# A change to a kernel

A Trainium2 kernel in raw Bass. Each change is traced through the code before it is run; then its result is given, and at the end why.

## The inputs

From the reference program:

~~~python
D_MODEL = 1024
BATCH = 1
SEQ = 256
DEPTH = 2
N_MEM = 256
HEAD_DIM = 64
EPS = 1e-6
MASK_VALUE = -1e9
LB_FLOOR = 1e-30
FOX_W = D_MODEL // 4
FOX_H = FOX_W // HEAD_DIM
FOX_BLOCK = 128
HG_W = D_MODEL // 4
HG_H = HG_W // HEAD_DIM
HG_K = HEAD_DIM
HG_V = HEAD_DIM
HG_CHUNK = 64
M2_W = D_MODEL // 2
M2_P = HEAD_DIM
M2_H = M2_W // M2_P
M2_G = 2
M2_N = 128
M2_CONV = 4
M2_CHUNK = 128
M2_CONV_CH = M2_W + 2 * M2_G * M2_N
D_MIX = FOX_W + HG_W + M2_W
IN_SPLITS = (FOX_W, FOX_W, FOX_W, FOX_H, HG_W, HG_W, HG_W, HG_W, M2_W, M2_CONV_CH, M2_H)
D_IN = 3 * FOX_W + FOX_H + 4 * HG_W + M2_W + M2_CONV_CH + M2_H
XA_H = 4
XA_D = D_MODEL // XA_H
D_FF = 128 * ((8 * D_MODEL // 3 + 127) // 128)
N_EXPERTS = 8
TOP_K = 2
MOE_BLOCK = 128
N_DENSE = (DEPTH + 1) // 2
N_MOE = DEPTH // 2
kernel_name = 'hybrid_fox_hgrn2_ssd_moe_trunk'
~~~

The reference program's inputs, by name, type and shape:

~~~text
x: float32 [1, 256, 1024]
mem: float32 [1, 256, 1024]
mix_norm_w: float32 [2, 1024]
w_in: float32 [2, 1024, 3340]
fox_f_bias: float32 [2, 4]
fox_norm_w: float32 [2, 256]
hg_lb_raw: float32 [2, 256]
hg_norm_w: float32 [2, 256]
m2_conv_w: float32 [2, 4, 1024]
m2_conv_b: float32 [2, 1024]
m2_dt_bias: float32 [2, 8]
m2_a_log: float32 [2, 8]
m2_d: float32 [2, 8]
m2_norm_w: float32 [2, 512]
w_out: float32 [2, 1024, 1024]
xa_norm_w: float32 [2, 1024]
xa_mem_norm_w: float32 [2, 1024]
xa_w_q: float32 [2, 1024, 1024]
xa_w_kv: float32 [2, 1024, 2048]
xa_w_o: float32 [2, 1024, 1024]
ffn_norm_w: float32 [2, 1024]
ffn_w1: float32 [1, 1024, 5632]
ffn_w2: float32 [1, 2816, 1024]
moe_router: float32 [1, 1024, 8]
moe_w1: float32 [1, 8, 1024, 5632]
moe_w2: float32 [1, 8, 2816, 1024]
final_norm_w: float32 [1024]
~~~

## The kernel

This version passes the check below. Parts that the changes do not touch are left out, as marked.

~~~python
from contextlib import ExitStack
import numpy as np
import concourse.bass as bass
from concourse import mybir
ALU = mybir.AluOpType
ACT = mybir.ActivationFunctionType
F32 = mybir.dt.float32
F32R = mybir.dt.float32r
U32 = mybir.dt.uint32
AX = mybir.AxisListType
P = 128
D = 1024
S = 256
NT = S // P
KT = D // P
DEPTH = 2
DFF = 2816
NF = DFF // P
NE = 8
DH = 64
FOX_H, HG_H, M2_H = 4, 4, 8
EPS = 1e-6
# ... lines 23 to 44 left out
LIGHT = P // 2
WHOLE = (4, 5, 6, 8, 9)
WHOLE2 = 3
def unit_chunks(u):
    return (2 * u, 2 * u + 1) if u < NF // 2 else (W1_CHUNKS + u - NF // 2,)
def turns():
# ... lines 51 to 64 stand in the diff
        ("z", "R"), ("xk0", "T"), ("xk1", "T"), ("xv0", "R"), ("out0", "R"), ("out1", "R"), ("xv1", "R"),
        ("xq0", "T"), ("xq1", "T"), ("xo0", "R"), ("xo1", "R"))
PIDX = {name: i for i, (name, _) in enumerate(PROJ)}
PAIRS = {"out0": "out1", "xo0": "xo1"}
CHUNKS = [(a, c) for name, _ in PROJ if name not in PAIRS.values()
# ... lines 70 to 77 left out
for _l in range(DEPTH):
    for _name, _w in _PER_LAYER:
        PCOL[_name, _l] = (_n, _n + _w)
        _n += _w
for _name, _w in (("lb_raw", 4), ("router", KT * NE), ("final_w", D)):
    PCOL[_name] = (_n, _n + _w)
    _n += _w
# ... lines 85 to 91 stand in the diff
NCONST = _n
def constants():
    r = np.arange(P)
    upto = (r[:, None] <= r[None, :]).astype(np.float32)
    one = np.ones((P, P), np.float32)
# ... lines 97 to 103 stand in the diff
    return np.concatenate([p.astype(np.float32) for p in parts], axis=1)
def level_masks():
    r = np.arange(P)
    masks = [r[:, None] == r[None, :]]
    for half in LEVELS:
        same = (r[:, None] // (2 * half)) == (r[None, :] // (2 * half))
        masks.append(same & ((r[:, None] // half) % 2 == 0) & ((r[None, :] // half) % 2 == 1))
    return np.stack(masks, axis=1).astype(np.uint32).reshape(P, -1)
def build(nc, x, mem, par, con, lvl, lin_w, ffn_w, out):
    groups = []
    for layer in range(DEPTH):
# ... lines 115 to 120 left out
    def evac_count(g):
        return sum(by_dve(q) == by_dve(g) for q in groups[:GI[g] + 1] if q[0] != "w1")
    def chunk0(layer, name=None):
# ... lines 124 to 131 left out
    with ExitStack() as ctx:
        def sb(name, shape, dt=F32):
            return ctx.enter_context(nc.sbuf_tensor(name, shape, dt))[:]
        def sem(name):
            return ctx.enter_context(nc.semaphore(name))
# ... lines 137 to 139 left out
        def over(name, at, n):
            return nc.alloc_sbuf_tensor_at(name, [P, n], F32R, offset=arena_at + 4 * at)[:]
# ... lines 142 to 149 left out
        xTh, xTl = sb("xTh", [P, KT, S], F32R), sb("xTl", [P, KT, S], F32R)
# ... lines 151 to 154 left out
        XG = P + LIGHT
# ... lines 156 to 179 left out
        def carve(at, *shape):
            n = int(np.prod(shape))
            assert at + n <= ARENA, at + n
            v = arena[:, at:at + n]
            if len(shape) == 1:
                return v
            names = "abcd"[:len(shape)]
            return v.rearrange(f"p ({' '.join(names)}) -> p {' '.join(names)}",
                               **{c: s for c, s in zip(names[1:], shape[1:])})
        def const(name):
            return consts[:, CCOL[name][0]:CCOL[name][1]]
        def par_(name, layer=None):
            a, b = PCOL[name if layer is None else (name, layer)]
            return params[:, a:b]
# ... lines 194 to 236 left out
        xnh, xnl = (over(name, at, NT * D).rearrange("p (t d) -> p t d", t=NT)
# ... lines 238 to 240 left out
        yHh, yHl = (over(name, at + (NF - D // P) * P, D) for name, at in (("yHh", 0), ("yHl", NF * P)))
# ... lines 242 to 244 left out
        lgated = carve(13056, 2, S)
        sel = over("sel", 13568, NT * 2 * P).rearrange("p (t s) -> p t s", t=NT)
# ... lines 247 to 255 stand in the diff
                          for name, at in (("lastLh", 0), ("lastLl", D)))
        squared = nc.alloc_sbuf_tensor_at("squared", [P, NT, D], F32, offset=mT_at + 4 * 2 * D)[:]
# ... lines 258 to 279 left out
        ssq = small_(20)
        rstd = small_(20)
        lg = small_(NT * NE).rearrange("p (t e) -> p t e", e=NE)
        top8 = small_(NT * 8).rearrange("p (t e) -> p t e", e=8)
        idx8 = small_(NT * 8).rearrange("p (t e) -> p t e", e=8)
        idxf = small_(NT * 8).rearrange("p (t e) -> p t e", e=8)
        gd = small_(NT)
# ... lines 287 to 305 left out
        pb = ctx.enter_context(nc.psum_tensor("pb", [P, 8, 512], F32))[:]
# ... lines 307 to 316 left out
        xn_ready = sem("xn_ready")
# ... lines 318 to 321 left out
        rows_ready = sem("rows_ready")
# ... lines 323 to 325 left out
        ss_ready = sem("ss_ready")
        rs_ready = sem("rs_ready")
        lin_act = sem("lin_act")
        lin_dve = sem("lin_dve")
# ... lines 330 to 383 left out
        g_ready = sem("g_ready")
        hT_hi = sem("hT_hi")
# ... lines 386 to 392 stand in the diff
        routed_ok = sem("routed_ok")
        x_loaded = [sem(f"x_loaded{i}") for i in range(XRING)]
# ... lines 395 to 419 left out
        last_hi = sem("last_hi")
        last_lo = sem("last_lo")
# ... lines 422 to 429 stand in the diff
        fin_ready = sem("fin_ready")
        fin_weighted = sem("fin_weighted")
# ... lines 432 to 457 left out
        def projected(eng, name, layer):
            eng.wait_ge(w_used, last_chunk(layer, name) + 1)
# ... lines 460 to 462 left out
        def rows_no(layer, what):
            i = ("mix", "mem", "heads", "m2", "xa", "ffn").index(what)
            return 6 * layer + i + (1 if layer and i else 0)
# ... lines 466 to 473 left out
        def _(sp):
            sp.dma_start(h[:, :, :], x.rearrange("b (t p) d -> p (b t) d", p=P)).then_inc(x_in, 16)
            early = CCOL["iota"][0]
            sp.dma_start(consts[:, 0:early], con[:, 0:early]).then_inc(first_in, 16)
            columns = PCOL["router"][0]
            sp.dma_start(params[:, 0:columns], par[:, 0:columns]).then_inc(first_in, 16)
            def load(n, src):
                if n >= RING:
                    sp.wait_ge(w_used, n - RING + 1)
                sp.dma_start(raw[:, n % RING, 0:width(n)], src[:, 0:width(n)]).then_inc(slot_loaded[n % RING], 16)
            for layer in range(DEPTH):
                for c in range(LIN_CHUNKS):
                    load(chunk0(layer, PROJ[0][0]) + c, lin_w[layer * LIN_CHUNKS + c])
                    if layer == 0 and c == RING + 3:
                        sp.dma_start(lmask[:, :, :].rearrange("p a b -> p (a b)"), lvl).then_inc(masks_in, 16)
                    if layer == 0 and c == RING - 1:
                        sp.dma_start(consts[:, early:], con[:, early:]).then_inc(tables_in, 16)
                        sp.dma_start(params[:, columns:], par[:, columns:]).then_inc(tables_in, 16)
# ... lines 492 to 494 left out
            sp.wait_ge(xa_o, 8)
            def load_experts(p):
                ids = {}
                for n, (kind, i, c) in enumerate(STREAM):
                    at = p * NSTREAM + n
                    if at >= XRING:
                        sp.wait_ge(w_used, MOE0 + at - XRING + 1)
# ... lines 502 to 508 stand in the diff
                        q = column(kind, i)
                        ids[kind, i] = sp.value_load(eid[0:1, q:q + 1].bitcast(U32), min_val=0, max_val=NE - 1)
                    e = ids.get((kind, i), 0)
                    slot = landed(p, n)[0]
                    sp.dma_start(xraw_slots[slot], ffn_w[1 + e, c]).then_inc(x_loaded[slot], 16)
            load_experts(0)
            sp.wait_ge(routed_ok, 1)
# ... lines 516 to 518 left out
            for t in range(NT):
                sp.wait_ge((fin_ready, fin_act)[t], 1)
                sp.dma_start(out.rearrange("b (t p) d -> p (b t) d", p=P)[:, t, :], xn[:, t, :]).then_inc(out_sent, 16)
            sp.wait_ge(out_sent, 16 * NT)
        @block.gpsimd
        def _(pool):
            pool.wait_ge(first_in, 32)
            roots = [0]
            def root(cols):
                pool.wait_ge(ss_ready, roots[0] + 1)
# ... lines 529 to 531 left out
                nc.gpsimd.tensor_tensor(rs, ss, const("minus_half")[:, 0:n].rearrange("p (t c) -> p t c", t=NT),
                                        ALU.pow).then_inc(rs_ready, 1)
            def root_rows():
                pool.wait_ge(ss_ready, roots[0] + 1)
                roots[0] += 1
                nc.gpsimd.tensor_tensor(rstd[:, 0:NT], ssq[:, 0:NT], const("minus_half")[:, 0:NT],
                                        ALU.pow).then_inc(rs_ready, 1)
# ... lines 539 to 564 left out
            def root_tile(t):
                pool.wait_ge(ss_ready, roots[0] + 1)
                roots[0] += 1
                nc.gpsimd.tensor_tensor(rstd[:, t:t + 1], ssq[:, t:t + 1], const("minus_half")[:, 0:1],
                                        ALU.pow).then_inc(rs_ready, 1)
# ... lines 570 to 586 left out
        def _(act):
# ... lines 588 to 599 left out
            def mean_square(src, by_dve=True):
                if by_dve:
                    squares[0] += 1
                    act.wait_ge(rows_ready, squares[0])
                squared_no[0] += 1
                nc.scalar.activation(sq[:, 1, :], src[:, 1, :], ACT.Square, scale=D ** -0.5,
                                     accum_out=ssq[:, 1:2]).then_inc(sq_act, 1)
            def square_tile(t, c=slice(0, D)):
                squares[0] += 1
                squared_no[0] += 1
                act.wait_ge(rows_ready, squares[0])
                nc.scalar.activation(xn[:, t, c], h[:, t, c], ACT.Square, scale=D ** -0.5,
                                     accum_out=ssq[:, t:t + 1]).then_inc(sq_act, 1)
            act.wait_ge(x_in, 16)
            mean_square(h, False)
            def scaled_unit(t, root):
                act.wait_ge(rs_ready, root)
                nc.scalar.activation(xn[:, t, 0:P], const("ident"), ACT.Copy, scale=rstd[:, t:t + 1]).then_inc(xn_act, 1)
# ... lines 618 to 634 left out
            def take(name, layer, *ops):
# ... lines 636 to 638 left out
                for dst, a, z, func, scale, one in ops:
                    src = pb[:, b:b + 2, a:z] if one is None else pb[:, b + one, a:z]
# ... lines 641 to 652 left out
            for layer in range(DEPTH):
# ... lines 654 to 672 left out
                    turn_out_tile(layer, "mix", mix_w, 1)
                split_to(gate0 + HRING)
                act.wait_ge(mem_in, 16 * (layer + 1))
# ... lines 676 to 683 stand in the diff
                act.wait_ge(xn_ready, rows_no(layer, "mem") + 1)
                for dst, odd, at in ((Qf, 0, 64), (Qf, 1, 0), (Kf, 0, 96), (Kf, 1, 32)):
                    rows = slice(at, at + 32)
                    unit = const("ident")[rows, at:at + 1].unsqueeze(2).to_broadcast([32, FOX_H // 2, S])
# ... lines 688 to 693 left out
                act.wait_ge(lin_act, evac_count(("hq_hf", layer)))
# ... lines 695 to 697 left out
                for one, dst, scale in ((0, Qf, DH ** -0.5), (1, Kf, 1.0)):
                    src = pb[:, bank("fq_fk", layer) + one, :].rearrange("p (a s) -> p a s", a=FOX_H // 2)
# ... lines 700 to 723 left out
                units = [const("units")[:, i:i + 1] for i in range(4)]
                sums = pb[:, 7, :].rearrange("p (r s) -> p r s", r=2)
                nc.scalar.activation(Qm, sums, ACT.Identity, scale=units[0], bias=units[1])
                nc.scalar.activation(Km, sums, ACT.Identity, scale=units[2], bias=units[3]).then_inc(m2_rows, 1)
# ... lines 728 to 735 left out
                def last_tap(i):
                    cw, cb = par_("conv_w", layer), par_("conv_b", layer)
                    act.wait_ge(lin_act, evac_count((f"xbc{i}", layer)))
# ... lines 739 to 831 left out
                split_to(last_chunk(layer, "xo1") + 1)
                if layer == DEPTH - 1:
                    nc.scalar.activation(rank_before, const("before"), ACT.Copy)
# ... lines 835 to 840 stand in the diff
                    turn_out_tile(layer, "ffn", par_("ffn_w", layer), t)
                after("xo1", layer)
                if layer == 0:
                    for j in range(NF // 2):
# ... lines 845 to 847 left out
                        nc.scalar.activation(silu[:, j % 2, :, :], pb[:, b:b + 2, 0:S], ACT.Silu).then_inc(silu_ready, 1)
                        act.wait_ge(g_ready, j + 1)
# ... lines 850 to 862 stand in the diff
            def experts(p):
                w = par_("ffn_w", 1)
                done = [HRING if p == 0 else HOMES]
                def splits_through(n):
                    while done[0] < NSPLIT and (done[0] < HOMES or SPLIT[done[0] - HOMES] <= n):
                        split_high(p, done[0])
                        done[0] += 1
                def first_hi_of(kind):
                    for r in (range(4) if kind == "H" else (4,)):
                        act.wait_ge(first_gathered, 5 * p + r + 1)
                        for k in (range(2 * r, 2 * r + 2) if kind == "H" else range(KT)):
                            if kind == "H":
                                src = pb[:, 4 + r, (k % 2) * P:(k % 2 + 1) * P]
# ... lines 876 to 882 left out
                def gathered_hi(i, phase):
                    for b in range(2):
                        act.wait_ge(gathered, (p * (PAIRS_E - 1) + i - 1) * 4 + 2 * phase + b + 1)
                        for x in range(2):
                            k = 4 * phase + 2 * b + x
                            src = pb[:, 3 * b, x * XG:(x + 1) * XG]
# ... lines 889 to 915 left out
                for a, (full, light) in enumerate(turns()):
# ... lines 917 to 924 left out
                    if full:
                        if u < NF // 2:
                            act.wait_ge(w_used, unit_end(p, "H", i, u))
# ... lines 928 to 930 left out
                        if u == UNITS - 1:
                            act.wait_ge(selT_ready, nth(p, i))
                            act.wait_ge(w_used, unit_end(p, "H", i, u))
# ... lines 934 to 959 left out
                nc.scalar.activation(lastLh[:, 512:D], pb[:, 5, :], ACT.Copy, scale=gs[:, 1:2]).then_inc(last_hi, 1)
# ... lines 961 to 976 left out
            act.wait_ge(rs_ready, 8 * DEPTH)
            nc.scalar.activation(xn[:, 1, :], xn[:, 1, :], ACT.Copy, scale=rstd[:, 1:2]).then_inc(fin_act, 1)
        @block.tensor
        def _(pe):
            ident = const("ident")
            upto, after, before, ones = const("upto"), const("after"), const("before"), const("ones")
# ... lines 983 to 987 left out
            def turn(no, rows, parts=range(4)):
                pe.wait_ge(xn_ready, rows + 1)
# ... lines 990 to 996 left out
            def turn_tile(layer, what, t):
                for b in range(4):
                    if what == "mix" and t and b >= 2:
                        pe.wait_ge(xT_lo, turn_no(layer, what) + b - 1)
                    for i in range(2):
                        k = 2 * b + i
# ... lines 1003 to 1008 stand in the diff
                nc.tensor.matmul(o, lh, rl, start=False, stop=False)
                return nc.tensor.matmul(o, ll, rh, start=False, stop=last)
            def parts(n):
                return whi[:, n % HRING, 0:width(n)], wlo[:, n % RING, 0:width(n)]
            def columns_ready(layer, what, k, t=0):
                count = 2 * (k // 2) + 2 if what == "ffn" else 4 * t + k // 2 + 1
                pe.wait_ge(xT_lo, turn_no(layer, what) + count)
# ... lines 1016 to 1029 left out
            def project(name, layer, act_in, chunks=(0, 1), norm=None):
                g = GI[name, layer]
                prev = groups[g - 2]
                if 0 in chunks and g >= 2 and prev[0] != "w1":
                    pe.wait_ge(lin_dve if by_dve(prev) else lin_act, evac_count(prev))
# ... lines 1035 to 1059 left out
            for layer in range(DEPTH):
# ... lines 1061 to 1063 left out
                else:
                    pe.wait_ge(xn_ready, rows_no(layer, "mix") + 1)
# ... lines 1066 to 1068 left out
                    pe.wait_ge(xn_ready, rows_no(layer, "mix") + 2)
# ... lines 1070 to 1086 left out
                pe.wait_ge(lin_act, evac_count(("fq_fk", layer)))
# ... lines 1088 to 1093 left out
                    nc.tensor.matmul(b[:, 0:P], ident, const("neg"), start=False, stop=True)
                    nc.tensor.matmul(b[:, P:3 * P], Qf[:, hd, P:S], Kf[:, hd, :], start=True, stop=False)
                    mm = nc.tensor.matmul(b[:, 2 * P:3 * P], ident, const("neg"), start=False, stop=True)
# ... lines 1097 to 1108 left out
                    nc.tensor.matmul(o[:, 0:P], Wm[:, 0, rnd, :], const("after"), start=True, stop=True)
# ... lines 1110 to 1209 left out
                def attend(hd):
                    if hd % 2:
                        pe.wait_ge(lin_act, evac_count((f"xq{hd // 2}", layer)))
# ... lines 1213 to 1249 left out
                project("xo0", layer, X, (0,))
                project("xo1", layer, X, (0,))
                pe.wait_ge(xa_ol, 2 * layer + 2)
# ... lines 1253 to 1259 stand in the diff
                turn_tile(layer, "ffn", 1)
                if layer == 0:
# ... lines 1262 to 1298 left out
                    second_product(W2_CHUNKS - 2, 1)
                    second_product(W2_CHUNKS - 1, 1)
# ... lines 1301 to 1319 stand in the diff
            nc.tensor.matmul(pb[:, 2, NE:2 * NE], rank_ones, routed_r[:, 0, :], start=True, stop=False)
            nc.tensor.matmul(pb[:, 2, NE:2 * NE], rank_before, routed_r[:, 1, :], start=False,
# ... lines 1322 to 1324 left out
                             stop=True).then_inc(rt_rank, 1)
            def experts(p):
# ... lines 1327 to 1332 stand in the diff
                            o, s, at = pb[:, 3, k * LIGHT:(k + 1) * LIGHT], slice(P, XG), KT
                        for t in range(NT):
                            for i, part in enumerate((xnh, xnl)):
# ... lines 1336 to 1391 left out
                def first_product(kind, i, j):
# ... lines 1393 to 1403 left out
                    for c in range(2):
                        if j == 0:
                            if i == 0:
                                pe.wait_ge(first_lo, 5 * p + (2 * c + 2 if kind == "H" else 5))
# ... lines 1408 to 1410 left out
                        for kk in range(KT // 2):
                            k = c * (KT // 2) + kk
                            first, last = k == 0, k == KT - 1
# ... lines 1414 to 1423 left out
                def second_product(kind, i, c, halves=range(2)):
# ... lines 1425 to 1437 left out
                    for k in range(2):
                        f = 2 * c + k
                        first, last = f == 0, f == NF - 1
# ... lines 1441 to 1464 left out
                def turn_light(i, j):
# ... lines 1466 to 1468 left out
                    for f in range(2):
                        mm = nc.tensor.transpose(pb[:, 7, f * LIGHT:(f + 1) * LIGHT],
                                                 lgated[0:LIGHT, j % 2, f * P:(f + 1) * P], ident[0:LIGHT, 0:LIGHT])
                    mm.then_inc(lhid_turned, 1)
                def last_bank(half, t):
# ... lines 1474 to 1480 stand in the diff
                        i, u = full
                        if u < NF // 2:
                            first_product("H", i, u)
                        else:
                            second_product("H", i, u - NF // 2).then_inc(w_used, 1)
# ... lines 1486 to 1537 left out
        def _(dve):
            chain, split = [0], [0]
            V = nc.vector
            def link(ins):
                chain[0] += 1
                ins.then_inc(dve_c, 1)
                dve.wait_ge(dve_c, chain[0])
            def split_to(n):
                while split[0] <= min(n, MOE0 - 1):
# ... lines 1547 to 1549 left out
                    V.tensor_tensor(wlo[:, m % RING, c], raw[:, m % RING, c], whi[:, m % HRING, c].bitcast(F32),
                                    ALU.subtract).then_inc(lo_ready, 1)
# ... lines 1552 to 1554 left out
            norms, squares = [0], [0]
            def root():
                norms[0] += 1
                dve.wait_ge(rs_ready, norms[0])
# ... lines 1559 to 1590 left out
            def square_tile1(c, at):
                link(V.scalar_tensor_tensor(out=xn[:, 1, c], in0=h[:, 1, c], scalar=1.0 / D, in1=h[:, 1, c],
                                            op0=ALU.mult, op1=ALU.mult, accum_out=ssq[:, at:at + 1]))
            def squares_of_tile():
                squares[0] += 1
                dve.wait_ge(sq_act, squares[0])
            def scaled_unit(t):
                root()
                V.tensor_scalar(xn[:, t, 0:P], const("ident"), rstd[:, t:t + 1], None, ALU.mult).then_inc(xn_ready, 1)
            def bc(ap, n):
                return ap.unsqueeze(2).to_broadcast([P, ap.shape[1], n])
            def split_low(p, i):
                n = SPLIT[i]
                slot = landed(p, n)[0]
                dve.wait_ge(hi_ready, split_no(p, n) + 1)
                V.tensor_tensor(xlo_slots[slot], xraw_slots[slot], high_home(p, n).bitcast(F32),
                                ALU.subtract).then_inc(lo_ready, 1)
            def add_rows(name, layer, half):
                projected(dve, name, layer)
                b = bank(name, layer)
                for t in (1, 0):
                    hh = h[:, t, half * 512:(half + 1) * 512]
                    V.tensor_tensor(hh, hh, pb[:, b + t, :], ALU.add).then_inc(lin_dve if t == 0 else (
# ... lines 1614 to 1625 left out
            ins.then_inc(xn_ready, 1)
            for layer in range(DEPTH):
# ... lines 1628 to 1645 left out
                else:
# ... lines 1647 to 1649 left out
                    V.tensor_scalar(ssq[:, 1:2], ssq[:, 1:2], EPS, None, ALU.add).then_inc(ss_ready, 1)
                    turn_out_tile(layer, "mix", mix_w, 0, range(2, 4))
                    scaled_unit(1)
                    turn_out_tile(layer, "mix", mix_w, 1)
                split_to(gate0 + HRING)
                dve.wait_ge(mem_in, 16 * (layer + 1))
# ... lines 1656 to 1664 stand in the diff
                    V.memset(Kl, 0.0)
                after("gate_small", layer)
                dve.wait_ge(lin_act, evac_count(("gate_small", layer)))
# ... lines 1668 to 1676 left out
                def convolve(half):
                    dve.wait_ge(lin_act, evac_count((f"xbc{half}", layer)))
# ... lines 1679 to 1838 left out
                V.tensor_tensor(xn[:, :, 256:512], xn[:, :, 256:512], gate, ALU.mult).then_inc(xn_ready, 1)
# ... lines 1840 to 1849 left out
                V.tensor_scalar(ss[:, :, 8:10], ss[:, :, 8:10], 1.0 / 256, EPS, ALU.mult, ALU.add).then_inc(ss_ready, 1)
# ... lines 1851 to 1855 left out
                ins.then_inc(xn_ready, 1)
# ... lines 1857 to 1863 left out
                dve.wait_ge(lin_dve, evac_count(("out1", layer)))
# ... lines 1865 to 1874 left out
                def softmax_scale(hd):
# ... lines 1876 to 1878 left out
                    V.tensor_tensor(Px[:, c, :], Px[:, c, :], bc(rinv[:, c], S), ALU.mult).then_inc(xa_pn, 1)
# ... lines 1880 to 1882 left out
                def outputs_lo(i):
                    dve.wait_ge(xa_oh, 2 * layer + i + 1)
                    V.tensor_tensor(xTl[:, 4 * i:4 * i + 4, :].rearrange("p (b a) s -> p b (a s)", a=2),
                                    pb[:, 4 + 2 * i:6 + 2 * i, :],
                                    xTh[:, 4 * i:4 * i + 4, :].rearrange("p (b a) s -> p b (a s)", a=2).bitcast(F32),
                                    ALU.subtract).then_inc(xa_ol, 1)
# ... lines 1889 to 1905 left out
                if layer == DEPTH - 1:
                    V.memset(keys, -1.0)
                    split_low(0, 0)
                def add_tile(t, half):
                    hh = h[:, t, half * 512:(half + 1) * 512]
                    return V.tensor_tensor(hh, hh, pb[:, bank(f"xo{half}", layer) + t, :], ALU.add)
# ... lines 1912 to 1917 stand in the diff
                square_tile1(slice(0, 512), 2)
                squares_of_tile()
                V.tensor_scalar(ssq[:, 0:1], ssq[:, 0:1], EPS, None, ALU.add).then_inc(ss_ready, 1)
                norms[0] += 1
                projected(dve, "xo1", layer)
                add_tile(1, 1).then_inc(lin_dve, 1)
                dve.wait_ge(lin_dve, evac_count(("xo1", layer)))
                square_tile1(slice(512, D), 3)
                V.scalar_tensor_tensor(out=ssq[:, 1:2], in0=ssq[:, 2:3], scalar=EPS, in1=ssq[:, 3:4], op0=ALU.add,
                                       op1=ALU.add).then_inc(ss_ready, 1)
                turn_out_tile(layer, "ffn", par_("ffn_w", layer), 0, range(1))
                scaled_unit(1)
                for b in range(4):
                    turn_out_tile(layer, "ffn", par_("ffn_w", layer), 1, (b,))
                    if b < 3:
                        turn_out_tile(layer, "ffn", par_("ffn_w", layer), 0, (b + 1,))
                after("xo1", layer)
                if layer == 0:
                    for j in range(NF // 2):
# ... lines 1937 to 1943 left out
                        V.tensor_tensor(hTl[:, 2 * j:2 * j + 2, :], gated[:, j % 2, :, :],
                                        hTh[:, 2 * j:2 * j + 2, :].bitcast(F32), ALU.subtract).then_inc(hT_lo, 1)
                    split_to(chunk0(0) + FFN_CHUNKS - 3 + HRING)
                    def add_tile(t):
                        hh = h[:, t, :].rearrange("p (n c) -> p n c", c=512)
                        return V.tensor_tensor(hh, hh, pb[:, 2 * t:2 * t + 2, :], ALU.add)
                    dve.wait_ge(tile0_done, 2)
                    add_tile(0).then_inc(rows_ready, 1)
                    squares_of_tile()
                    V.tensor_scalar(ssq[:, 0:1], ssq[:, 0:1], EPS, None, ALU.add).then_inc(ss_ready, 1)
# ... lines 1954 to 1981 stand in the diff
                for t in range(NT):
                    ins = V.tensor_scalar(sel[:, t, 0:P], const("iota"), scalars[t], None, ALU.is_equal)
# ... lines 1984 to 1995 left out
            def first_lo_of(p, kind):
                w = par_("ffn_w", 1)
                for r in (range(4) if kind == "H" else (4,)):
                    dve.wait_ge(first_hi, 5 * p + r + 1)
                    for k in (range(2 * r, 2 * r + 2) if kind == "H" else range(KT)):
                        if kind == "H":
                            low, src, s = xgHl, pb[:, 4 + r, (k % 2) * P:(k % 2 + 1) * P], slice(0, P)
                        else:
                            low, src, s = xgLl, pb[:, 3, k * LIGHT:(k + 1) * LIGHT], slice(P, XG)
                        ins = V.scalar_tensor_tensor(out=low[:, k, :], in0=src, scalar=w[:, k:k + 1],
# ... lines 2006 to 2017 stand in the diff
            link(V.max_index(eid.bitcast(U32), sorted_keys, keys))
            V.tensor_copy(eidf, eid.bitcast(U32)).then_inc(sorted_ok, 1)
            V.tensor_scalar(excess[:, 0:1], sorted_keys[:, 0:1], -(NE * P + NE - 0.5), None, ALU.add)
            V.tensor_scalar(excess[:, 1:2], sorted_keys[:, 3:4], -(NE * LIGHT + NE - 0.5), None, ALU.add)
# ... lines 2022 to 2027 stand in the diff
            def in_order(dst, src):
                for t in range(NT):
                    ins = V.tensor_tensor(picked[:, t, :, :], slot_of, src[:, t, :].unsqueeze(1).to_broadcast([P, NE, NE]),
# ... lines 2031 to 2048 left out
            def experts(p):
# ... lines 2050 to 2071 left out
                def hidden_lo(i, j):
# ... lines 2073 to 2075 left out
                    V.tensor_tensor(xhTl[:, 2 * j:2 * j + 2, :], pb[:, 6, 0:S].rearrange("p (f s) -> p f s", f=2),
                                    xhTh[:, 2 * j:2 * j + 2, :].bitcast(F32), ALU.subtract).then_inc(hT_lo, 1)
                def light_hidden_lo(i, j):
                    dve.wait_ge(lhT_hi, pair_no(p, i, j))
                    V.tensor_tensor(xhL[:, 2 * j:2 * j + 2, 1, :], pb[:, 7, 0:P].rearrange("p (f s) -> p f s", f=2),
                                    xhL[:, 2 * j:2 * j + 2, 0, :].bitcast(F32), ALU.subtract).then_inc(lhT_lo, 1)
# ... lines 2082 to 2088 left out
                for a, (full, light) in enumerate(turns()):
# ... lines 2090 to 2097 left out
                    if full:
# ... lines 2099 to 2104 left out
                        if u == UNITS - 1:
                            dve.wait_ge(yH_hi, nth(p, i))
                            V.scalar_tensor_tensor(out=yHl.rearrange("p (a c) -> p a c", a=2), in0=pb[:, 1:3, :],
                                                   scalar=gs[:, 0:1],
                                                   in1=yHh.rearrange("p (a c) -> p a c", a=2).bitcast(F32),
                                                   op0=ALU.mult, op1=ALU.subtract).then_inc(yH_lo, 1)
# ... lines 2111 to 2172 left out
def kernel(**inputs):
# ... lines 2174 to 2218 left out
    ffn = np.stack([swiglu(a["ffn_w1"][0], a["ffn_w2"][0], False)] +
# ... lines 2220 to 2233 left out
~~~

## The check

Each version is built for the chip and then run in the instruction-level simulator with its race detector on. The run must end, and the outputs must be finite and agree with the reference within bounds. A version can fail by a data race, a semaphore race, a deadlock, NaN or inf, wrong values, a read of memory that it has not written, or a refusal by the build. The simulator fills memory that was never written with NaN and refuses most reads of bytes that still belong to an earlier tile. The race detector takes semaphore waits and drains, with what follows from them, as order. Queue order serves between TensorE's matmuls and transposes, except in the row-tile case below; on another engine it does not order a compute instruction's write after an earlier compute instruction's read, whatever the distance. It also counts as data races, when nothing orders them, two engines on one PSUM bank and 32-partition quadrant, reads included; two matmuls from different row tiles of one tiling mode into one bank and quadrant; and two Pool instructions in which different Q7 cores both read or both write the same 16 partitions, the cores being counted from each operand's start partition. A wait on an engine's compute instruction covers its earlier compute instructions. Most reads of SBUF or PSUM bytes last written under another tensor's name are refused, padding included.

## Change 1, to the kernel above

~~~diff
--- before.py
+++ after.py
@@ -51,14 +51,14 @@
     total = PAIRS_E * UNITS
     return [((divmod(a, UNITS) if a < total else None), (divmod(a - LAG, UNITS) if a >= LAG else None))
             for a in range(total + LAG)]
-def whole(kind, c):
+def whole(kind, i, c):
     if c >= W1_CHUNKS:
         return kind == "H" and c < W1_CHUNKS + WHOLE2
-    return kind == "H" and c % 2 == 1 and c // 2 in WHOLE
+    return kind == "H" and c % 2 == 1 and (c // 2 in WHOLE or i == c // 2 == 0)
 STREAM = [(kind, at[0], c) for step in turns() for kind, at in zip("HL", step) if at
           for c in unit_chunks(at[1])]
 SIDX = {chunk: n for n, chunk in enumerate(STREAM)}
-SPLIT = [n for n, (kind, _, c) in enumerate(STREAM) if not whole(kind, c)]
+SPLIT = [n for n, chunk in enumerate(STREAM) if not whole(*chunk)]
 SPLIT_NO = {n: i for i, n in enumerate(SPLIT)}
 NSTREAM, NSPLIT = len(STREAM), len(SPLIT)
 PROJ = (("gate_small", "R"), ("hq_hf", "T"), ("fq_fk", "T"), ("fv_hi", "R"), ("xbc0", "T"), ("xbc1", "T"),
@@ -85,7 +85,7 @@
 NPAR = _n
 CCOL = {}
 _n = 0
-for _name, _w in (("ident", P), ("minus_half", 20), ("iota", P), ("pair", NE), ("units", 4), ("neg", P), ("upto", P),
+for _name, _w in (("ident", P), ("minus_half", 20), ("iota", P), ("units", 4), ("neg", P), ("upto", P),
                   ("ones", P), ("after", P), ("m2mask", 3 * P), ("before", P), ("restart", 2 * S)):
     CCOL[_name] = (_n, _n + _w)
     _n += _w
@@ -97,7 +97,6 @@
     row = [(np.arange(P)[:, None] % 32 == i) * 1.0 for i in range(4)]
     restart = np.broadcast_to((np.arange(2 * S) % 64 != 0).astype(np.float32), (P, 2 * S))
     parts = [np.eye(P, dtype=np.float32), np.full((P, 20), -0.5), np.broadcast_to(np.arange(P), (P, P)),
-             (r[:, None] % NE == np.arange(NE)[None, :]) & (r[:, None] < 2 * NE),
              np.concatenate([row[0] - row[2], row[1] + row[3], row[3] - row[1], row[0] + row[2]], axis=1),
              (upto - np.eye(P)) * NEG, upto, one, (r[:, None] > r[None, :]) * 1.0,
              upto, one, upto, upto - np.eye(P), restart]
@@ -247,9 +246,9 @@
         selT = over("selT", 14080, 2 * S).rearrange("p (e s) -> p e s", e=2)
         rank_before, rank_ones = over("rank_before", 14592, P), over("rank_ones", 14592 + P, P)
         routed_r = over("routed_r", 14592 + 2 * P, NT * NE).rearrange("p (t e) -> p t e", e=NE)
-        lgT = carve(14864, S)
+        hT = carve(0, NT, KT, P)
         RAW6 = 15392
-        router_parts = over("router_parts", 17440, KT * 2 * NE).rearrange("p (k a e) -> p k a e", a=2, e=NE)
+        router_w = carve(17440, KT, NE)
         yLh, yLl = (nc.alloc_sbuf_tensor_at(name, [P, D], F32R, offset=xT_at + 4 * (2 * NF * LIGHT + at))[:]
                     for name, at in (("yLh", -2 * D), ("yLl", -D)))
         lastLh, lastLl = (nc.alloc_sbuf_tensor_at(name, [P, D], F32R, offset=mT_at + 4 * at)[:]
@@ -386,7 +385,10 @@
         hT_lo = sem("hT_lo")
         xn_hi = sem("xn_hi")
         xn_lo = sem("xn_lo")
-        router_split = sem("router_split")
+        router_scaled = sem("router_scaled")
+        h_turned = sem("h_turned")
+        hT_act = sem("hT_act")
+        hT_dve = sem("hT_dve")
         rank_tables = sem("rank_tables")
         rt_sum = sem("rt_sum")
         rt_rank = sem("rt_rank")
@@ -422,8 +424,6 @@
         last_spread = sem("last_spread")
         last_added = sem("last_added")
         ffn_added = sem("ffn_added")
-        rt_cols = sem("rt_cols")
-        rt_copied = sem("rt_copied")
         rt_lg = sem("rt_lg")
         rt_d = sem("rt_d")
         rt_e = sem("rt_e")
@@ -502,7 +502,7 @@
                     elif 2 <= at < 2 + RING:
                         sp.wait_ge(w_used, MOE0 + at - 2 - RING + 1)
                     elif at == XRING - 1:
-                        sp.wait_ge(xn_lo, 2)
+                        sp.wait_ge(xn_lo, 3)
                     if (kind, i) != ("H", 0) and (kind, i) not in ids:
                         if len(ids) == 0:
                             sp.wait_ge(sorted_ok, 1)
@@ -676,8 +676,6 @@
                 mean_square(memrows, False)
                 if layer == 0:
                     act.wait_ge(tables_in, 32)
-                    nc.scalar.activation(router_parts[:, :, 0, :], par_("router").rearrange("p (k e) -> p k e", e=NE),
-                                         ACT.Copy).then_inc(router_split, 1)
                 take("gate_small", layer, (gate, 0, 256, ACT.Silu, 1.0, None),
                      (raw12, 256, 268, ACT.Copy, 1.0, None))
                 take("hq_hf", layer, (cols(hqT), 0, 512, ACT.Silu, 1.0, 0), (cols(hfT), 0, 512, ACT.Copy, 1.0, 1))
@@ -835,6 +833,8 @@
                     nc.scalar.activation(rank_ones, const("ones"), ACT.Copy).then_inc(rank_tables, 1)
                     split_high(0, 0)
                 square_tile(0)
+                if layer == DEPTH - 1:
+                    break
                 split_to(last_chunk(layer, "xo1") + 2)
                 scaled_unit(0, 8 * layer + 6)
                 for t in range(NT):
@@ -850,13 +850,21 @@
                         nc.scalar.activation(hTh[:, 2 * j:2 * j + 2, :], gated[:, j % 2, :, :],
                                              ACT.Copy).then_inc(hT_hi, 1)
                     split_to(chunk0(0) + FFN_CHUNKS - 3 + HRING)
-            for t in range(NT):
-                if t:
-                    act.wait_ge(xn_ready, rows_no(1, "ffn") + 1)
+            def rows_hi(t):
+                act.wait_ge(rs_ready, 8 * (DEPTH - 1) + 6 + t)
                 nc.scalar.activation(xnh[:, t, :], h[:, t, :], ACT.Copy, scale=rstd[:, t:t + 1]).then_inc(xn_hi, 1)
-            act.wait_ge(rt_cols, 1)
-            nc.scalar.activation(lgT[0:2 * NE, :], pb[0:2 * NE, 0, 0:S], ACT.Copy).then_inc(rt_copied, 1)
+            def columns_of(t, k, n, b):
+                src = pb[:, b, 0:n * P].rearrange("p (k s) -> p k s", k=n)
+                nc.scalar.activation(hT[:, t, k:k + n, :], src, ACT.Copy).then_inc(hT_act, 1)
+            act.wait_ge(h_turned, 1)
+            columns_of(0, 0, 4, 4)
+            rows_hi(0)
             split_high(0, 1)
+            act.wait_ge(h_turned, 3)
+            columns_of(1, 0, 4, 6)
+            act.wait_ge(h_turned, 4)
+            columns_of(1, 4, 2, 7)
+            rows_hi(1)
             split_high(0, 2)
             act.wait_ge(rt_d, 1)
             nc.scalar.activation(ge, gd, ACT.Exp).then_inc(rt_e, 1)
@@ -1003,6 +1011,10 @@
                         mm = nc.tensor.matmul(pb[:, tile_bank(what, t, b), i * P:(i + 1) * P],
                                               h[:, t, k * P:(k + 1) * P], xn[:, t, 0:P], start=True, stop=True)
                     mm.then_inc(turned, 1)
+            def turn_rows(t, blocks, b):
+                for i, k in enumerate(blocks):
+                    mm = nc.tensor.transpose(pb[:, b, i * P:(i + 1) * P], h[:, t, k * P:(k + 1) * P], ident)
+                mm.then_inc(h_turned, 1)
             def split_product(o, lhs, rhs, first, last):
                 (lh, ll), (rh, rl) = lhs, rhs
                 nc.tensor.matmul(o, lh, rh, start=first, stop=False)
@@ -1253,7 +1265,13 @@
                 rows_product("xo0", layer, X, 1, 0)
                 rows_product("xo1", layer, X, 1, 0).then_inc(tile0_done, 1)
                 rows_product("xo0", layer, X, 1, 1)
+                if layer == DEPTH - 1:
+                    pe.wait_ge(rows_ready, 3 * DEPTH)
+                    turn_rows(0, range(4), 4)
+                    turn_rows(0, range(4, KT), 5)
                 rows_product("xo1", layer, X, 1, 1)
+                if layer == DEPTH - 1:
+                    break
                 pe.wait_ge(xn_act, layer + 1)
                 turn_tile(layer, "ffn", 0)
                 pe.wait_ge(xn_ready, rows_no(layer, "ffn") + 1)
@@ -1301,19 +1319,25 @@
             def keep_going(n):
                 for i in range(n):
                     nc.tensor.matmul(pb[:, 5, 0:P], ident, ident, start=True, stop=True)
-            pe.wait_ge(router_split, 2)
-            for k in range(KT):
-                columns_ready(1, "ffn", k, 1)
-                w = router_parts[:, k, :, :].rearrange("p a e -> p (a e)")
-                nc.tensor.matmul(pb[0:2 * NE, 0, 0:S], w, xTh[:, k, :], start=(k == 0), stop=False)
-                mm = nc.tensor.matmul(pb[0:2 * NE, 0, 0:S], w, xTl[:, k, :], start=False, stop=(k == KT - 1))
-            mm.then_inc(rt_cols, 1)
-            pe.wait_ge(rt_copied, 1)
+            pe.wait_ge(lin_dve, evac_count(("xo0", DEPTH - 1)))
+            turn_rows(1, range(4), 6)
+            pe.wait_ge(lin_dve, evac_count(("xo1", DEPTH - 1)))
+            turn_rows(1, range(4, 6), 7)
+            pe.wait_ge(hT_dve, 1)
+            turn_rows(1, range(6, KT), 5)
+            pe.wait_ge(router_scaled, 1)
             for t in range(NT):
-                mm = nc.tensor.matmul(pb[:, 4, t * NE:(t + 1) * NE], lgT[0:2 * NE, t * P:(t + 1) * P],
-                                      const("pair")[0:2 * NE, :], start=True, stop=True)
-            mm.then_inc(rt_lg, 1)
-            keep_going(8)
+                for k in range(KT):
+                    if k == 0:
+                        pe.wait_ge(hT_act, t + 1)
+                    if t and k == 4:
+                        pe.wait_ge(hT_act, 3)
+                    if k == (6 if t else 4):
+                        pe.wait_ge(hT_dve, t + 1)
+                    mm = nc.tensor.matmul(pb[:, 4 + 2 * t, 0:NE], hT[:, t, k, :], router_w[:, k, :],
+                                          start=(k == 0), stop=(k == KT - 1))
+                mm.then_inc(rt_lg, 1)
+            keep_going(4)
             pe.wait_ge(rank_tables, 1)
             pe.wait_ge(rt_sum, 1)
             nc.tensor.matmul(pb[:, 2, 0:NE], rank_before, routed_r[:, 0, :], start=True, stop=True)
@@ -1327,6 +1351,8 @@
                 def gather_first(kind):
                     pe.wait_ge(sel_ready, 5 * p + (1 if kind == "H" else 2))
                     for k in range(KT):
+                        if kind == "H" and p == 0 and k % 4 == 0:
+                            pe.wait_ge(xn_lo, 2 + k // 4)
                         if kind == "H":
                             o, s, at = pb[:, 4 + k // 2, (k % 2) * P:(k % 2 + 1) * P], slice(0, P), 2
                         else:
@@ -1474,7 +1500,6 @@
                     return pb[:, (0, 3, 6, 7)[2 * half + t], :]
                 if p == 0:
                     keep_going(4)
-                    pe.wait_ge(xn_lo, 2)
                 gather_first("H")
                 for a, (full, light) in enumerate(turns()):
                     if full:
@@ -1656,9 +1681,8 @@
                 normalise(memrows)
                 if layer == 0:
                     dve.wait_ge(tables_in, 32)
-                    dve.wait_ge(router_split, 1)
-                    V.tensor_tensor(router_parts[:, :, 1, :], par_("router").rearrange("p (k e) -> p k e", e=NE),
-                                    router_parts[:, :, 0, :].bitcast(F32), ALU.subtract).then_inc(router_split, 1)
+                    V.tensor_tensor(router_w, par_("router").rearrange("p (k e) -> p k e", e=NE),
+                                    bc(par_("ffn_w", 1), NE), ALU.mult).then_inc(router_scaled, 1)
                 V.memset(xraw[:, :, 0:3], 0.0)
                 if layer == 0:
                     V.memset(Ql, 0.0)
@@ -1912,6 +1936,8 @@
                 dve.wait_ge(tile0_done, 2 * layer + 1)
                 add_tile(0, 0)
                 add_tile(0, 1).then_inc(rows_ready, 1)
+                if layer == DEPTH - 1:
+                    break
                 projected(dve, "xo0", layer)
                 add_tile(1, 0).then_inc(lin_dve, 1)
                 dve.wait_ge(lin_dve, evac_count(("xo0", layer)))
@@ -1954,28 +1980,45 @@
                     scaled_unit(0)
                     dve.wait_ge(w_used, chunk0(0) + FFN_CHUNKS)
                     add_tile(1).then_inc(rows_ready, 1)
-            def rows_lo(t):
+            def rows_lo(t, c=slice(0, D)):
                 dve.wait_ge(xn_hi, t + 1)
-                V.scalar_tensor_tensor(out=xnl[:, t, :], in0=h[:, t, :], scalar=rstd[:, t:t + 1],
-                                       in1=xnh[:, t, :].bitcast(F32), op0=ALU.mult, op1=ALU.subtract).then_inc(xn_lo, 1)
-            rows_lo(0)
-            dve.wait_ge(rt_lg, 1)
-            link(V.tensor_copy(lg, pb[:, 4, 0:NT * NE].rearrange("p (t e) -> p t e", e=NE)))
-            for t in range(NT):
+                V.scalar_tensor_tensor(out=xnl[:, t, c], in0=h[:, t, c], scalar=rstd[:, t:t + 1],
+                                       in1=xnh[:, t, c].bitcast(F32), op0=ALU.mult, op1=ALU.subtract).then_inc(xn_lo, 1)
+            iota8 = const("iota")[:, 0:NE]
+            def highest_two(t):
+                dve.wait_ge(rt_lg, t + 1)
+                link(V.tensor_copy(lg[:, t, :], pb[:, 4 + 2 * t, 0:NE]))
                 link(V.max(top8[:, t, :], lg[:, t, :]))
                 link(V.max_index(idx8[:, t, :].bitcast(U32), top8[:, t, :], lg[:, t, :]))
-                ins = V.tensor_copy(idxf[:, t, :], idx8[:, t, :].bitcast(U32))
-            link(ins)
-            iota8 = const("iota")[:, 0:NE]
-            for t in range(NT):
+                link(V.tensor_copy(idxf[:, t, :], idx8[:, t, :].bitcast(U32)))
                 V.tensor_scalar(oh[:, t, :], iota8, idxf[:, t, 0:1], None, ALU.is_equal)
-                ins = V.tensor_scalar(lg[:, t, :], iota8, idxf[:, t, 1:2], None, ALU.is_equal)
-            link(ins)
+                link(V.tensor_scalar(lg[:, t, :], iota8, idxf[:, t, 1:2], None, ALU.is_equal))
+            last = DEPTH - 1
+            squares_of_tile()
+            V.tensor_scalar(ssq[:, 0:1], ssq[:, 0:1], EPS, None, ALU.add).then_inc(ss_ready, 1)
+            projected(dve, "xo0", last)
+            add_tile(1, 0).then_inc(lin_dve, 1)
+            dve.wait_ge(lin_dve, evac_count(("xo0", last)))
+            square_tile1(slice(0, 512), 2)
+            dve.wait_ge(h_turned, 2)
+            V.tensor_copy(hT[:, 0, 4:KT, :], pb[:, 5, :].rearrange("p (k s) -> p k s", k=4)).then_inc(hT_dve, 1)
+            rows_lo(0)
+            projected(dve, "xo1", last)
+            add_tile(1, 1).then_inc(lin_dve, 1)
+            dve.wait_ge(lin_dve, evac_count(("xo1", last)))
+            square_tile1(slice(512, D), 3)
+            V.scalar_tensor_tensor(out=ssq[:, 1:2], in0=ssq[:, 2:3], scalar=EPS, in1=ssq[:, 3:4], op0=ALU.add,
+                                   op1=ALU.add).then_inc(ss_ready, 1)
+            norms[0] += 2
+            dve.wait_ge(h_turned, 5)
+            V.tensor_copy(hT[:, 1, 6:KT, :],
+                          pb[:, 5, 0:2 * P].rearrange("p (k s) -> p k s", k=2)).then_inc(hT_dve, 1)
+            highest_two(0)
+            highest_two(1)
             V.tensor_tensor(routed_r, oh, lg, ALU.add).then_inc(rt_sum, 1)
+            rows_lo(1, slice(0, 512))
             link(V.tensor_tensor(routed, oh, lg, ALU.add))
             link(V.tensor_scalar(routed, routed, -4.0 * S, 4.0 * S, ALU.mult, ALU.add))
-            V.tensor_tensor(gd, top8[:, :, 1], top8[:, :, 0], ALU.subtract).then_inc(rt_d, 1)
-            rows_lo(1)
             dve.wait_ge(rt_rank, 1)
             link(V.tensor_tensor(pos, routed, pb[:, 2, 0:NT * NE].rearrange("p (t e) -> p t e", e=NE), ALU.add))
             def select_full(scalars):
@@ -2006,12 +2049,13 @@
                                                      in1=xgh[:, k, s].bitcast(F32), op0=ALU.mult, op1=ALU.subtract)
                     ins.then_inc(first_lo, 1)
             select_full([pos[:, t, 0:1] for t in range(NT)]).then_inc(sel_ready, 1)
+            rows_lo(1, slice(512, D))
+            link(V.tensor_tensor(gd, top8[:, :, 1], top8[:, :, 0], ALU.subtract))
+            V.tensor_tensor(gd, gd, rstd[:, 0:NT], ALU.mult).then_inc(rt_d, 1)
+            first_lo_of(0, "H")
             split_low(0, 1)
-            first_lo_of(0, "H")
-            split_low(0, 2)
             dve.wait_ge(rt_rank, 2)
             counts = pb[:, 3, 0:NE]
-            iota8 = const("iota")[:, 0:NE]
             link(V.scalar_tensor_tensor(out=keys[:, 1:NE], in0=counts[:, 1:NE], scalar=float(NE), in1=iota8[:, 1:NE],
                                         op0=ALU.mult, op1=ALU.add))
             link(V.max(sorted_keys, keys))
@@ -2022,6 +2066,7 @@
             link(V.tensor_scalar(excess[:, 2:3], counts[:, 0:1], -(P + 0.5), None, ALU.add))
             link(V.tensor_reduce(most, excess, AX.X, ALU.max))
             V.tensor_scalar(over_flag.bitcast(U32), most, 0.0, None, ALU.is_gt).then_inc(routed_ok, 1)
+            split_low(0, 2)
             dve.wait_ge(sorted_ok, 1)
             link(V.tensor_tensor(slot_of, iota8.unsqueeze(1).to_broadcast([P, NE, NE]),
                                  eidf.unsqueeze(2).to_broadcast([P, NE, NE]), ALU.is_equal))
~~~

### Trace

1. The diff, in order.
- `whole` takes `(kind, i, c)`, so H chunk 1 of pair 0 is used whole; `SPLIT` calls `whole(*chunk)`.
- Const `pair` goes from `CCOL` and from `constants()`.
- `lgT` and `router_parts` go; `hT = carve(0, 2, 8, 128)` and `router_w = carve(17440, 8, 8)` come.
- Semaphores `router_scaled`, `h_turned`, `hT_act`, `hT_dve` come; `router_split`, `rt_cols`, `rt_copied` go.
- SP waits `xn_lo` 3, not 2.
- ACT breaks out of layer 1 after `square_tile(0)`, then runs `columns_of`, `rows_hi` and splits.
- PE gains `turn_rows` (banks 4 to 7), breaks in layer 1, and computes logits in banks 4 and 6. The `xn_lo` wait moves into `gather_first`.
- DVE computes `router_w`, breaks in layer 1, and reorders the norm, copies, top two, `rows_lo` halves, `gd` and `split_low`.

2. Constants. With `pair` gone from both lists, the order is ident, minus_half, iota, units, neg and so on in both. `early = CCOL["iota"][0]` keeps its value. Line closed.

3. Stream. `turns()` begins with H (0,0), chunks 0 and 1. `i == c // 2 == 0` makes n=1 whole, so `SPLIT` starts 0, 2, 3. `split_high(0, 1)` and `split_low(0, 1)` now handle n=2, and index 2 handles n=3. Both sides use `SPLIT[i]` or `split_no`, so they agree. The whole branch of `first_product` is left out; whole chunks with odd c already exist for units 4, 5, 6, 8, 9. Chunk loads at 2 and 3 wait on `w_used` MOE0-RING+1 and +2, which earlier products supply.

4. `router_w`. DVE writes it after `tables_in` 32, shape [P,8,8]; `bc(par_("ffn_w", 1), NE)` is also [P,8,8]. It is 64 fp32 where 128 were reserved. PE reads it under the arena's name after `router_scaled` 1. Both matmul operands are F32, both in SBUF. Logits lack `rstd`, a positive row factor, so the top two keep their order. `gd` is multiplied by `rstd[:, 0:NT]` after a `link`, restoring the difference given to Exp.

5. Does PE read `h` tile 0 too early? `pe.wait_ge(rows_ready, 3 * DEPTH)` asks for 6. Layer 0 appears to give cross attention 1, FFN tile 0 2, then tiles 0 and 1 of the next norm 3 and 4; layer 1 gives 5 and then 6 at `add_tile(0, 1)`. The increment for 1 and 5 is cut in the printed text, but the `rows_ready` waits through `squares[0]` fit. Tile 1 columns 0:512 are read after `lin_dve` for xo0, and columns 512: after `lin_dve` for xo1, both incremented by the matching `add_tile`.

6. PSUM banks. `h_turned` 1: tile 0, bank 4. 2: bank 5. 3: tile 1, bank 6. 4: blocks 4,5, bank 7. 5: blocks 6,7, bank 5. Bank 5 is rewritten only after `hT_dve` 1, the DVE copy out. Logits t=0 write bank 4 after `hT_act` 1; t=1 writes bank 6 after `hT_act` 2. At t=1, k=4 waits `hT_act` 3 and k=6 waits `hT_dve` 2, matching the increments. `keep_going(4)` writes bank 5, whose last DVE read is covered by `hT_dve` 2. DVE reads banks 4 and 6 for `lg`; gathers into 4 to 7 come after `rt_sum`, issued after both reads. The attention outputs in 4 to 7 were drained by `xa_ol` 2*layer+2 before the turns. The `bank` function is left out; xo groups starting before that drain point to banks 0 to 3. The Trainium skill treats two engines on one bank and quadrant as a collision, and no such pair is unordered here.

7. Does `hT` at 0..2048 overwrite something live? ACT's first write follows `h_turned` 1, after PE's attention work and after `rows_ready` from DVE. Expert outputs `yHh` at 1792 and the hidden tiles come after PE's logits. `xnh` stays live alongside hidden tiles, so its region should be elsewhere; the exact offset is left out.

8. ACT against the weight ring. `split_high(0, 1)` now runs after `h_turned` 1 and `rs_ready` 14, while xo1 tile 1 may be running. Could it overwrite weights being read? The interleaved pairs put xo0's second chunk at MOE0-2 and xo1's at MOE0-1. With a ring of three, index 1 replaces xo0's, whose last product is before `turn_rows(0, range(4), 4)`. Index 2 comes after `h_turned` 4, which follows xo1. The body of `split_high` and the `HRING` value are left out; nothing printed shows an overlap.

9. Norm counts. `scaled_unit(0, 8 * layer + 6)` gave 14; `rows_hi` waits 14 and 15. DVE no longer waits on `rs_ready` itself, but `rows_lo(t)` waits `xn_hi` t+1, which ACT raises after reading `rstd[t]`. The `gd` product follows `rows_lo(1, ...)`, so both columns are covered. `norms[0] += 2` matches the old one plus one `root()`.

10. DVE chain. `lg` copy, `max`, `max_index`, `idxf`, and the second one-hot are all linked; `oh` precedes a linked instruction, and that wait covers it. `lg` is overwritten only after its readers finished. `add_tile` is redefined with two arguments in layer 1 before the break, with `layer` equal to 1.

11. Waiting cycle? PE waits `lin_dve` xo1; DVE reaches it after `rows_lo(0)`, needing `xn_hi` 1; ACT gives that after `h_turned` 1 and Pool's root from `ss_ready`. DVE's `h_turned` 2 precedes that PE wait. ACT's `h_turned` 3 and 4 need only DVE adds. `rt_lg` needs `hT_act` 3 and `hT_dve` 2, both before the consumers. `xn_lo` counts 1, 2, 3: gather k=0 waits 2, k=4 waits 3, and the third follows `sel_ready` without needing PE's second half. SP's wait of 3 asks nothing later of DVE than the gather does. `rt_d` now comes after `sel_ready`, while ACT's next duties come after it. `split_low(0, 2)` after `routed_ok` needs only ACT's earlier split.

12. Removed turns took `xn_ready`, `xn_act`, `xT_lo` and `after("xo1")` with them for layer 1; the printed later code waits on none of those past that point, and xo1's weights were already split.

13. The riskiest new access is the early `split_high(0, 1)` beside xo1's last product, closed as far as visible by `h_turned` 1 following `rows_product("xo0", layer, X, 1, 1)`. Next is the reuse of bank 5, closed by `pe.wait_ge(hT_dve, 1)`. No fault follows from the printed lines; the forecast is a pass.

Verdict before the run: it passes the check (chance of passing: 77 in 100).

### Result

The version passed the check. It also gave the right result on a Trainium2 chip.

## Why change 1 passed

A near version failed with a data race:

~~~text
PsumBankConflict: PSUM bank conflict (core 0): DVE READ(pb) and the earlier Activation READ(pb) both use PSUM bank 7, partitions 0-31, and nothing orders them: the earlier instruction is Activation instruction #398 and engine DVE is only synchronized with Activation instructions through #395.
Prior Instruction I-4257 : ACT Activation wait:S[h_turned]>=4 out=[dt.float32@arena_set+1536:[[17600, 128], [1, 256]]] in=[dt.float32@pb_set+3584:[[4096, 128], [1, 256]], 0, 1, 0] func=ActivationFunctionType.Copy  update:S[hT_act]++1
[cut]
~~~

From that version to this one (the hunks that bear on the fault; one other is left out):

~~~diff
--- before.py
+++ after.py
@@ -854,15 +854,15 @@
                 act.wait_ge(rs_ready, 8 * (DEPTH - 1) + 6 + t)
                 nc.scalar.activation(xnh[:, t, :], h[:, t, :], ACT.Copy, scale=rstd[:, t:t + 1]).then_inc(xn_hi, 1)
-            def columns_of(t, k, n):
-                src = pb[:, 4 + 2 * t + k // 4, 0:n * P].rearrange("p (k s) -> p k s", k=n)
+            def columns_of(t, k, n, b):
+                src = pb[:, b, 0:n * P].rearrange("p (k s) -> p k s", k=n)
                 nc.scalar.activation(hT[:, t, k:k + n, :], src, ACT.Copy).then_inc(hT_act, 1)
             act.wait_ge(h_turned, 1)
-            columns_of(0, 0, 4)
+            columns_of(0, 0, 4, 4)
             rows_hi(0)
             split_high(0, 1)
             act.wait_ge(h_turned, 3)
-            columns_of(1, 0, 4)
+            columns_of(1, 0, 4, 6)
             act.wait_ge(h_turned, 4)
-            columns_of(1, 4, 2)
+            columns_of(1, 4, 2, 7)
             rows_hi(1)
             split_high(0, 2)
@@ -1012,8 +1012,7 @@
                                               h[:, t, k * P:(k + 1) * P], xn[:, t, 0:P], start=True, stop=True)
                     mm.then_inc(turned, 1)
-            def turn_rows(t, half):
-                for i in range(4):
-                    k = 4 * half + i
-                    mm = nc.tensor.transpose(pb[:, 4 + 2 * t + half, i * P:(i + 1) * P], h[:, t, k * P:(k + 1) * P], ident)
+            def turn_rows(t, blocks, b):
+                for i, k in enumerate(blocks):
+                    mm = nc.tensor.transpose(pb[:, b, i * P:(i + 1) * P], h[:, t, k * P:(k + 1) * P], ident)
                 mm.then_inc(h_turned, 1)
             def split_product(o, lhs, rhs, first, last):
@@ -1322,7 +1321,9 @@
                     nc.tensor.matmul(pb[:, 5, 0:P], ident, ident, start=True, stop=True)
             pe.wait_ge(lin_dve, evac_count(("xo0", DEPTH - 1)))
-            turn_rows(1, 0)
+            turn_rows(1, range(4), 6)
             pe.wait_ge(lin_dve, evac_count(("xo1", DEPTH - 1)))
-            turn_rows(1, 1)
+            turn_rows(1, range(4, 6), 7)
+            pe.wait_ge(hT_dve, 1)
+            turn_rows(1, range(6, KT), 5)
             pe.wait_ge(router_scaled, 1)
             for t in range(NT):
@@ -2010,7 +2011,7 @@
                                    op1=ALU.add).then_inc(ss_ready, 1)
             norms[0] += 2
-            dve.wait_ge(h_turned, 4)
+            dve.wait_ge(h_turned, 5)
             V.tensor_copy(hT[:, 1, 6:KT, :],
-                          pb[:, 7, 2 * P:4 * P].rearrange("p (k s) -> p k s", k=2)).then_inc(hT_dve, 1)
+                          pb[:, 5, 0:2 * P].rearrange("p (k s) -> p k s", k=2)).then_inc(hT_dve, 1)
             highest_two(0)
             highest_two(1)
~~~

The tightest place is the turned tile 1 of `h`. ACT copies blocks 4 and 5, DVE copies blocks 6 and 7, and no wait orders the two copies. They are safe only because they read different PSUM banks: `turn_rows(1, range(4, 6), 7)` feeds ACT's `columns_of(1, 4, 2, 7)`, while `turn_rows(1, range(6, KT), 5)` feeds the DVE copy from `pb[:, 5, 0:2 * P]`. Bank 5 is free by then, because `pe.wait_ge(hT_dve, 1)` covers DVE's copy of tile 0.

The near version turned all four blocks into bank 7 with `turn_rows(1, 1)`. The message names ACT's read at `pb_set+3584`, which is 7 * 512, of 256 elements, written at arena 1024 + 4 * 128 = 1536. It names DVE only as `READ(pb)`; the pair is likely the copy from `pb[:, 7, 2 * P:4 * P]`. Both waited for `h_turned` 4, which orders each behind PE and neither behind the other.

The deciding rule stands in the message and the check: two engines on one bank and quadrant need order, reads included. The Trainium skill's PSUM page agrees, and reports ScalarE and VectorE reads at disjoint columns colliding on trn2. The near version on a chip: not run.

The trace in hindsight. The forecast was right. Step 6 decided it: it gives each turn its bank, and the counts recompute, with `h_turned` 4 for bank 7, 5 for bank 5, and `hT_dve` 1 before bank 5 is written again. It says only that "no such pair is unordered"; it does not single out the concurrent ACT and DVE copies of tile 1, whose separate banks are the real protection. Step 13 ranked the early `split_high(0, 1)` above the banks.

Step 8 rested on a guessed "ring of three" and an unprinted `split_high`; step 6 on the unprinted `bank`, step 7 on the `xnh` offset, step 5 on a cut increment. The pass found no fault in any of these, though it does not confirm the ring of three.

To carry over. When a change shares the copying of one PSUM result between ScalarE and VectorE, check for each pair of copies with no wait between them that they read different banks or different quadrants; disjoint columns of one bank, or a common wait on TensorE, do not suffice.
